# A change to a kernel

A Trainium2 kernel in raw Bass. Each change is traced through the code before it is run; then its result is given, and at the end why.

## The inputs

From the reference program:

~~~python
D_MODEL = 1024
BATCH = 1
SEQ = 256
DEPTH = 1
HEAD_DIM = 64
MIX_WIDTH = D_MODEL
FOX_WIDTH = MIX_WIDTH // 2
SB_WIDTH = MIX_WIDTH - FOX_WIDTH
N_FOX_HEADS = FOX_WIDTH // HEAD_DIM
N_SB_HEADS = SB_WIDTH // HEAD_DIM
IN_PROJ_WIDTH = 3 * FOX_WIDTH + 3 * SB_WIDTH + N_FOX_HEADS
Q_BLOCK = 128
N_MEM = 256
N_XATTN_HEADS = 4
XATTN_HEAD_DIM = D_MODEL // N_XATTN_HEADS
N_GROUPS = 4
EXPERTS_PER_GROUP = 4
N_EXPERTS = N_GROUPS * EXPERTS_PER_GROUP
TOP_K_IN_GROUP = 2
D_FF_EXPERT = D_MODEL // 4
EPS = 1e-6
DEPTH_2 = 2
GRID_W = 64
CTX_LEN = 256
F_GROUPS = 4
F_GROUP_DIM = D_MODEL // 16
F_WIDTH = F_GROUPS * F_GROUP_DIM
M_HEADS = 4
M_HEAD_DIM = 3 * D_MODEL // 32
M_WIDTH = M_HEADS * M_HEAD_DIM
M_CHUNK = 64
K_CONV = 5
A_HEADS = 4
A_NOPE = 64
A_ROPE = 32
A_V = 3 * D_MODEL // 32
A_WIDTH = A_HEADS * A_V
Q_LORA = D_MODEL // 4
KV_LORA = D_MODEL // 8
ROPE_THETA = 10000.0
MLP_HIDDEN = 4 * D_MODEL
MIX_WIDTH_2 = F_WIDTH + M_WIDTH + A_WIDTH
_drawn_inputs = setup_inputs
def setup_inputs(seed=0):
    out = dict(first_inputs(seed))
    for name, value in second_inputs(seed + 1).items():
        if name != "x":
            out[name + "_2"] = value
    return out
def setup_inputs(seed=0):
    import zlib
    import numpy as np
    out = dict(_drawn_inputs(seed))
    spreads = {}
    factors = {'norm_fox_out': 2.827,
     'norm_sb_out': 2.868,
     'norm_xattn': 8.0,
     'norm_mem': 8.0,
     'norm_ffn': 3.016,
     'b_router_group': 64.0,
     'b_router_expert': 6.702,
     'norm_final': 2.692,
     'g_norm1_2': 8.0,
     'g_norm2_2': 4.611,
     'g_mlstm_2': 27.814,
     'g_q_norm_2': 8.0,
     'g_kv_norm_2': 8.0}
    for name, (base, spread) in spreads.items():
        noise = np.random.default_rng([zlib.crc32(name.encode()), seed]).standard_normal(out[name].shape)
        drawn = base * np.exp(spread * noise) if base else spread * noise
        out[name] = __import__('jax').numpy.asarray(drawn.astype(out[name].dtype))
    for name, factor in factors.items():
        out[name] = (out[name] * factor).astype(out[name].dtype)
    return out
~~~

## The kernel

This version passes the check below. Parts that the changes do not touch are left out, as marked.

~~~python
from contextlib import ExitStack
import numpy as np
import concourse.bass as bass
from concourse import mybir
F32 = mybir.dt.float32
F32R = mybir.dt.float32r
ALU = mybir.AluOpType
ACT = mybir.ActivationFunctionType
AX_X = mybir.AxisListType.X
P = 128
D = 1024
KT = D // P
# ... lines 13 to 29 left out
CTX, LAT, ALL = slice(0, T), slice(T, 2 * T), slice(0, 2 * T)
# ... lines 31 to 46 left out
_COLS = [("ones", 128), ("g_mix", 8), ("g_mem", 8), ("eps", 1), ("tiny", 1), ("c16", P), ("b_forget", 1), ("ident", 128),
         ("nones", 128), ("ntri", 128), ("m_le", 512), ("m_ge", 514), ("cdsd", 256), ("cn", 512), ("sn", 512),
         ("cos", 256), ("sin", 256), ("rot", 96), ("w4", 8), ("g_xattn", 8), ("g_ffn", 8), ("g_fin1", 8), ("g_fox", 4),
         ("g_sb", 4), ("b_route", 1), ("b_mod", 192), ("g_fin2", 8)]
# ... lines 51 to 62 left out
N_LCOLS = 1408
NORM_LIST = [("mix", 4, 2), ("mem", 4, 2), ("fox", 2, 2), ("sb", 2, 2), ("xattn", 4, 2), ("ffn", 4, 2), ("ctx", 4, 2),
# ... lines 65 to 74 left out
for _i, (_name, _steps, _halves) in enumerate(NORM_LIST):
    NORM[_name], STEPS[_name], HALVES[_name] = _i, _steps, _halves
# ... lines 77 to 101 left out
def value_count(name, step):
    return V_AT[name] + (_HEAD_STEPS.index(step) if name.startswith("y_") else step) + 1
def normed(name):
    if name == "xattn":
        return JOBS.emptied(JOBS.number("xq", 3))
# ... lines 107 to 110 left out
    return "norm_out", OUT_NORMS.index(name) + 1
NG = 4
EG = NE // NG
# ... lines 114 to 127 left out
for _e in range(N_CROWD + 1):
    if _e < N_CROWD:
        GU.append(S_MOE + len(MOE_ORDER))
        MOE_ORDER += [(1 + _e // EG, 6 * (_e % EG) + _j) for _j in range(4)]
# ... lines 132 to 134 left out
    else:
        DN.append(S_MOE + len(MOE_ORDER))
        MOE_ORDER += [(1 + (_e - 1) // EG, 6 * ((_e - 1) % EG) + 4 + _j) for _j in range(2)]
assert len(MOE_ORDER) == N_MOE
N_MOD = 48
MOD_QK = 6
# ... lines 141 to 152 stand in the diff
        UNITS += [(f"mctx{_l}", h, None) for h in range(MH)]
    UNITS += [(f"mlat{_l}", h, q) for h in range(MH) for q in range(TB)]
UNIT0 = {}
for _i, _u in enumerate(UNITS):
    UNIT0.setdefault(_u[0], _i)
class Jobs:
    def __init__(self):
        self.first, self.engines, self.counted = {}, [], []
    def add(self, phase, count, engine, counted=True):
        self.first[phase] = len(self.engines)
        self.engines += [engine] * count
        self.counted += [counted] * count
    def number(self, phase, j=0):
        return self.first[phase] + j
    def full(self, n):
        return self.counted[: n + 1].count(True)
    def emptied(self, n):
        engine = self.engines[n]
        if engine.startswith("mlstm"):
            return "ml_sum", MH * (int(engine[-1]) + 1)
        return f"job_emptied_{engine}", self.engines[: n + 1].count(engine)
JOBS = Jobs()
for _phase, _count, _engine in [("qk", 8, "act"), ("v", 4, "act"), ("xkv", 8, "act"), ("out1", 4, "dve"),
                                ("xq", 4, "dve"), ("xo", 4, "dve")]:
    JOBS.add(_phase, _count, _engine)
JOBS.add("moe_y", 4, "dve", False)
for _l in range(NL):
    _w = 2 if _l == 0 else 1
    for _phase, _count, _engine in [("mqk", 8, "act"), ("mv", 4, "act"), ("mo", 4, "act"), ("cq", 2, "act"),
# ... lines 182 to 186 left out
        JOBS.add(f"{_phase}_{_l}", _count, _engine, _phase != "mlstm")
def build(nc, w_stream, mod_stream, c_rows, ml_dram, table_in, small_in, x_in, mem_in, ctx_in, out):
    with ExitStack() as stack:
        sems = {}
        def S(name):
            if name not in sems:
                sems[name] = stack.enter_context(nc.semaphore(name))
            return sems[name]
        base = (nc.sbuf_base + 31) // 32 * 32
        top = [0]
        def at(name, shape, off, dtype=F32):
            n = int(np.prod(shape[1:]))
            return nc.alloc_sbuf_tensor_at(name, list(shape), dtype, offset=base + 4 * off)
# ... lines 200 to 204 left out
        lw = at("lw", [P, N_LCOLS], lw_at)
# ... lines 206 to 222 left out
        modv = at("modv", [P, 192], take(192))
        gmod = at("gmod", [P, 2 * NL, 16], take(64))
        macc = at("macc", [P, 8], take(16))
# ... lines 226 to 232 left out
        w0 = take(16464)
        assert base + 4 * top[0] <= nc.sbuf_top, (base + 4 * top[0], nc.sbuf_top)
# ... lines 235 to 241 left out
        spent = at("spent", [P, 4, T], w0 + 12288)
# ... lines 243 to 292 left out
        pair = [stack.enter_context(nc.psum_tensor(f"pair{i}", [P, 1024], F32)) for i in range(4)]
        bank = [pair[i // 2][:, 512 * (i % 2):512 * (i % 2) + 512] for i in range(8)]
        uh_f32 = at("uh_f32", [P, KT, 2 * T], uh_at)
        late_slot = [at("mod_w0", [P, 1024], lw_at), at("mod_w1", [P, 1024], sq_at + 2048)]
        late_c = at("mod_c", [P, 2, 1024], rows_at + 512)
        mod_w = [[uh_f32[:, 4 * k:4 * k + 4, CTX] for k in range(2)], [late_slot[k][:, :] for k in range(2)]]
# ... lines 299 to 305 stand in the diff
        def tab(name, rows=P):
            a, n = COL[name]
            return table[0:rows, a:a + n]
        def ltab(name):
            a, n = LCOL[name]
            return lw[:, a:a + n]
# ... lines 312 to 314 left out
        rt_bank = bank[JOBS.number("moe_y", 3) % 4]
        gate_banks = [bank[6], bank[JOBS.number("moe_y", 2) % 4]]
        turn_banks = [bank[JOBS.number("moe_y", 0) % 4], bank[JOBS.number("moe_y", 1) % 4], bank[6], bank[7]]
# ... lines 318 to 328 left out
        def crowd(g):
            return slice((g - 1) * P, g * P)
        TRI = [(0, 0), (1, 1), (0, 1)]
        def tri(c):
            return slice(c * P, (c + 1) * P)
        def sm_parts(i):
            kind, _, q = UNITS[i]
            if kind == "fox":
                return [slice(0, P), slice(P, 3 * P)]
            return [slice(0, T), slice(T, 2 * T)] if q is None else [slice(0, 512)]
# ... lines 339 to 342 left out
        class Chain:
            def __init__(self, eng, name):
                self.eng, self.sem, self.n, self.more = eng, S(name), 0, None
            def link(self, ins):
                ins.then_inc(self.sem, 1)
                self.n += 1
                self.eng.wait_ge(self.sem, self.n if self.more is None else self.more + self.n)
            def loop(self, i, per):
                self.start, self.per, self.more = self.n, per, i * per
            def end(self, turns):
                assert self.n - self.start == self.per, (self.n - self.start, self.per)
                self.n, self.more = self.start + self.per * turns, None
        def full(eng, phase, j=0):
            n = JOBS.number(phase, j)
            eng.wait_ge(S("job_full"), JOBS.full(n))
            return bank[n % 4]
        def emptied(ins, engine):
            ins.then_inc(S(f"job_emptied_{engine}"), 1)
        def wait_emptied(eng, phase, j):
            sem, count = JOBS.emptied(JOBS.number(phase, j))
            eng.wait_ge(S(sem), count)
        def lin_cols(l):
            return ALL if l == 0 else LAT
        def mlb(l, i):
            return JOBS.number(f"mlstm_{l}", i) % 4
        def ml_pair(l, h):
            return pair[mlb(l, 2 * (h % 2)) // 2][:, :].rearrange("p (d t) -> p d t", d=2)
        ML_STEPS = [(h, kb) for h in range(MH) for kb in range(4)]
        def ml_span(l, kb, d):
            if kb < 2:
                lo = P if (kb, d) == (1, 0) else 0
                return slice(lo, 512) if l == 0 else LAT
            return (slice(T, 512), slice(T, T + P), slice(T + P, 512), slice(T, 512))[2 * (kb - 2) + d]
# ... lines 376 to 384 left out
        rb_head = [[lw[:, 0:1024].rearrange("p (d t) -> p d t", d=2), ml[:, 0:2, :]],
# ... lines 386 to 392 left out
        def _(sp):
            for t in range(4):
                sp.dma_start(res[:, 2 * t:2 * t + 2, LAT], x_in[:, 2 * t:2 * t + 2, :]).then_inc(S(f"x_in{t}"), 16)
            sp.dma_start(table[:, 0:N_EARLY], table_in[:, 0:N_EARLY]).then_inc(S("early_in"), 16)
            for s in range(RING):
# ... lines 398 to 404 stand in the diff
            def pieces(lo, hi):
                head = min(hi, -(-lo // RING) * RING)
                for n in range(lo, head):
                    piece(n % RING, w_stream[n], n + 1 - RING)
                with sp.Fori(head // RING, hi // RING) as i:
# ... lines 410 to 415 left out
            for t, (g, j) in enumerate(MOE_ORDER):
                if g and len(at_group) == 1 or not at_group:
                    sp.wait_ge(S("moe_first"), 1 + len(at_group))
                    for k in (range(1) if not at_group else range(1, NG)):
                        lo = CROWD_AT if k else S_MOE
                        at_group.append(sp.value_load(first_i[0:1, k:k + 1], min_val=lo,
# ... lines 422 to 425 left out
            for t in range(4):
                sp.wait_ge(S("fin2_tile"), 2 * t + 2)
                sp.dma_start(out[:, 2 * t:2 * t + 2, :], res[:, 2 * t:2 * t + 2, LAT]).then_inc(S("stored"), 16)
            sp.wait_ge(S("stored"), 64)
        @block.gpsimd
        def _(pool):
# ... lines 432 to 436 left out
            def load_c(dst):
                for k in range(2):
                    src = c_all[:, k * 1024:(k + 1) * 1024].to_broadcast([P, 1024])
                    if len(dst[k].shape) == 3:
                        src = src.rearrange("p (a b) -> p a b", a=4)
                    pool.dma_start(dst[k], src).then_inc(S("mod_c_in"), 16)
            def load_w(dst, g, first):
                if g >= first + 2:
                    pool.wait_ge(S("mod_used"), g - 1)
                src = mod_stream[g]
                if len(dst.shape) == 3:
                    src = src.rearrange("p (a b) -> p a b", a=4)
                pool.dma_start(dst, src).then_inc(S(f"mod_in{g % 2}"), 16)
            load_c(qk_c)
            for g in range(MOD_QK):
                load_w(qk_w[g % 2], g, 0)
            pool.wait_ge(S("u_v"), normed("mem")[1])
            pool.dma_start(res[:, :, CTX], ctx_in).then_inc(S("ctx_in"), 16)
            pool.wait_ge(S("job_full"), JOBS.full(JOBS.number("v", 3)))
            load_c(fox_c)
            for g in range(MOD_QK, MOD_QK + len(MOD_FOX)):
# ... lines 458 to 465 stand in the diff
                cols = lin_cols(l)
                pool.dma_start(rb(l, h, k, cols), ml_dram[l, :, h, cols].rearrange("(o d) t -> o d t", o=1)
                               .to_broadcast([P, 2, cols.stop - cols.start])).then_inc(S(f"rb_in{h}_{k}"), 16)
            for l in range(NL):
                cols = lin_cols(l)
# ... lines 471 to 477 left out
                pool.wait_ge(S("job_full"), JOBS.full(JOBS.number(f"va_{l}", 3)))
# ... lines 479 to 492 left out
                    for q in range(4):
                        for dst, src in ((uh, yfh), (ul, yfl)):
                            pool.tensor_copy(dst[MD:P, 4 * j + q, cols],
                                             src[32 * q:32 * q + 32, j, cols]).then_inc(S("y_moved"), 1)
# ... lines 497 to 504 stand in the diff
        def _(act):
            ch = Chain(act, "act_step")
            hi_at = [0]
            hi_end = [S_MOE]
# ... lines 509 to 532 left out
            def root(name, p, n, width, dst=None, eps=None):
                i = NORM[name]
                act.wait_ge(S("norm_ms"), i + 1)
                if i and name not in ("ctx", "n1_0", "fin1"):
                    sem, count = normed(NORM_LIST[i - 1][0])
                    act.wait_ge(S(sem), count)
# ... lines 539 to 542 left out
            def round_u(name, i, parts, ready=None):
                sem, count = ready or ("u_v", value_count(name, i))
                act.wait_ge(S(sem), count)
# ... lines 546 to 572 left out
            def log1p_rows(src, dst, sem_in, count, sem_out):
                act.wait_ge(S(sem_in), count)
# ... lines 575 to 586 left out
            for s in range(8):
# ... lines 588 to 590 left out
                emptied(act.activation(qk[:, 2 * s:2 * s + 2, :], b[:, :].rearrange("p (a t) -> p a t", a=2), ACT.Copy,
# ... lines 592 to 599 left out
            for s in range(4):
# ... lines 601 to 604 left out
                emptied(act.activation(v1[:, :, s * T:(s + 1) * T], b[:, :].rearrange("p (a t) -> p a t", a=2),
                                       ACT.Copy), "act")
            for i in range(NF + 1):
                if i < NF:
# ... lines 609 to 611 left out
                    if i == 0:
                        act.wait_ge(S("mod_used"), MOD_QK)
                    dst = kx[:, 2 * i:2 * i + 2, :] if i < 4 else vx[:, :, (i - 4) * T:(i - 3) * T]
                    emptied(act.activation(dst, b[:, :].rearrange("p (a t) -> p a t", a=2), ACT.Copy), "act")
# ... lines 616 to 642 left out
            def added_squares(name, phase, first, hi, v):
                for t in range(4):
                    split(first + 2 * t + 1 + AHEAD)
# ... lines 646 to 649 left out
                split(first + 8 + AHEAD)
# ... lines 651 to 703 left out
            def crowd_out(g):
                act.wait_ge(S("crowd_y"), g)
                act.activation(xgh[:, :, crowd(g)], pair[3][:, :].rearrange("p (f t) -> p f t", f=KT),
# ... lines 707 to 723 left out
            def round_ctx(k):
                round_u("c1_0", k, [(uh[:, k, CTX], uv[:, k, CTX], modv[:, 2 * k + 1:2 * k + 2])])
            def weighted_square(t):
                wait_emptied(act, "moe_y", t)
# ... lines 728 to 746 left out
            def round_mod(l, k2):
                first = l * 48 + (0 if k2 == 0 else 24)
                name = f"n{k2 + 1}_{l}"
                for k in range(KT):
                    parts = []
                    for which, cols in ((0, LAT), (1, CTX)):
                        if which and (k2 == 1 and l == NL - 1 or k2 == 0 and l == 0):
                            continue
                        c = 2 * (first + k) + which
                        parts.append((uh[:, k, cols], uv[:, k, cols], modv[:, c:c + 1]))
                    round_u(name, k, parts)
            for l in range(NL):
# ... lines 759 to 764 left out
                for j in range(8):
# ... lines 766 to 781 left out
                    emptied(last, "act")
                split(p0 + 11 + AHEAD)
                for j in range(4):
                    b = full(act, f"mv_{l}", j)
                    emptied(act.activation(mv[:, j, :, 0:MD], b[:, 0:384].rearrange("p (h d) -> p h d", h=MH), ACT.Copy),
                            "act")
# ... lines 788 to 799 stand in the diff
                    emptied(act.activation(cq[:, j, cols], b[:, 0:n], ACT.Copy), "act")
                split(p0 + 18 + AHEAD)
                b = full(act, f"ckv_{l}", 0)
                emptied(act.activation(ckv[:, :], b[:, :], ACT.Copy), "act")
                wait_emptied(act, f"ckv_{l}", 0)
# ... lines 805 to 809 left out
                for j in range(2):
                    split(p0 + 19 + j + AHEAD)
                    b = full(act, f"pf_{l}", j)
                    emptied(act.activation(pf[:, j, cols], b[:, 0:n], ACT.Copy), "act")
# ... lines 814 to 819 left out
                def spectrum(s, phase):
                    sc = slice(cols.start + s * T, cols.start + (s + 1) * T)
                    for ft in range(2):
# ... lines 823 to 827 left out
                        emptied(last, "act")
# ... lines 829 to 838 left out
                for h in range(MH):
                    b = full(act, f"uq_{l}", h)
                    emptied(act.activation(qa[:, h, cols], b[0:MD, 0:n], ACT.Copy, scale=MD ** -0.5), "act")
                for h in range(MH):
                    b = full(act, f"kn_{l}", h)
                    emptied(act.activation(ka[0:64, h, :], b[0:64, :], ACT.Copy), "act")
                for j in range(4):
                    b = full(act, f"va_{l}", j)
                    emptied(act.activation(va[:, j, :], b[:, 0:384], ACT.Copy), "act")
# ... lines 848 to 853 left out
                def round_y(i):
# ... lines 855 to 857 left out
                    else:
                        j = i - MH
                        round_u(f"y_{l}", i, [(yfh[:, j, cols], yf[:, j, cols], None)],
                                JOBS.emptied(JOBS.number(f"fy1_{l}" if l == 0 else f"fy0_{l}", j)))
# ... lines 862 to 917 left out
                for half, name in enumerate("ab"):
                    pu = p0 + N_IN2 + N_OUT2 + half * 32
                    b0, f0 = JOBS.number(f"up{name}_{l}"), JOBS.full(JOBS.number(f"up{name}_{l}"))
                    h0 = (2 * l + half) * MC
                    split(pu + AHEAD - 1)
                    with act.Fori(0, MC // 4) as i:
                        for j in range(4):
# ... lines 925 to 931 left out
                            act.wait_ge(S("job_emptied_act"),
                                        i * 4 + (JOBS.emptied(b0)[1] + j))
                            act.activation(v, r, ACT.Square)
                            act.activation(hh[:, bass.ds(i * 4 + j, 1), 0:n].rearrange("p a b -> p (a b)"), r,
# ... lines 936 to 938 left out
                    if half == 0:
                        with act.Fori(0, 4) as i:
                            split_turn(i, 4, pd, AHEAD, AHEAD + 3)
                    else:
                        nxt = "n1_1" if l == 0 else "fin2"
                        turns = 4 if l < NL - 1 else 3
                        b1 = JOBS.emptied(JOBS.number(f"dnb_{l}"))[1]
                        def down_squares(i, fixed=None):
                            for j in range(2):
# ... lines 948 to 950 left out
                                src = res[:, bass.ds(i * 2 + j, 1), c] if fixed is None else res[:, 2 * fixed + j, c]
# ... lines 952 to 964 left out
        def _(pe):
# ... lines 966 to 972 left out
            def claim(phase, j=0):
                n = JOBS.number(phase, j)
                if n >= 4:
                    sem, count = JOBS.emptied(n - 4)
                    pe.wait_ge(S(sem), count)
# ... lines 978 to 997 left out
            def turn_over(count, b):
                for _ in range(count):
# ... lines 1000 to 1032 left out
            def linear(phase, j, n, cols, first=0, ready=None, src=(uh, ul)):
                b = bank[JOBS.number(phase, j) % 4] if first else claim(phase, j)
                for m in range(first, 2):
# ... lines 1036 to 1042 left out
            def linears(phase, n, cols, ready, src=(uh, ul)):
# ... lines 1044 to 1046 left out
                linear(phase, 1, n + 2, cols, first=1, src=src)
# ... lines 1048 to 1055 left out
            def token_major(phase, j, n, c0):
                b = claim(phase, j)
                for p in range(2):
                    parts(n + p)
                    for tb in range(TB):
                        for k in range(4):
                            t = slice(c0 + tb * P, c0 + (tb + 1) * P)
# ... lines 1063 to 1084 left out
            def scores(i):
# ... lines 1086 to 1089 left out
                if kind == "fox":
                    r = slice((h % 2) * HD, (h % 2) * HD + HD)
# ... lines 1092 to 1122 left out
            def weighted(i):
# ... lines 1124 to 1128 left out
                if kind == "fox":
                    r = slice((h % 2) * HD, (h % 2) * HD + HD)
# ... lines 1131 to 1162 left out
            for h in range(NF + 3):
                if h < NF:
# ... lines 1165 to 1170 left out
                    r = slice((h % 2) * HD, (h % 2) * HD + HD)
# ... lines 1172 to 1176 left out
                    if h == 1:
                        wait_emptied(pe, "xkv", 6)
                        turn_over(12, JOBS.number("xkv", 6) % 4)
# ... lines 1180 to 1192 left out
                if h >= 3:
# ... lines 1194 to 1199 left out
                    r = slice((g % 2) * HD, (g % 2) * HD + HD)
# ... lines 1201 to 1212 left out
            linear("out1", 1, S_OUT + 2, LAT, first=1)
            for s in range(2, 4):
                linear("out1", s, S_OUT + 2 * s, LAT)
            linears_by_two("xq", S_XQ, slice(0, T), "xattn", lambda: norm("xattn", P, T), (xh, xl))
# ... lines 1217 to 1229 left out
            y0 = JOBS.number("moe_y")
            y_banks = [claim("moe_y", j) for j in range(4)]
            few_rows(S_RT, rt_bank, slice(0, T), "ffn", (fh, fl), lambda: norm("ffn", P, T)).then_inc(S("rt_logits"), 1)
# ... lines 1233 to 1238 left out
            def turn_tokens(c):
                if c == 3:
                    pe.wait_ge(S("norm_rstd"), NORM["ffn"] + 1)
                for j in range(4):
                    f, tok = 4 * (c % 2) + j, slice(c // 2 * P, c // 2 * P + P)
# ... lines 1244 to 1334 left out
            def crowd_down(e):
                g, first = 1 + e // EG, e % EG == 0
                pe.wait_ge(S("crowd_lo"), e + 1)
                if first and g > 1:
                    pe.wait_ge(S("crowd_y_lo"), g - 1)
                for m in range(2):
                    parts(DN[e] + m)
                    x = slice(m * P, (m + 1) * P)
                    for c in range(2):
                        last = prod_t(bank[6 + c], DN[e] + m, c * 512, 512, hidh[:, e % 2, x], hidl[:, e % 2, x],
                                      first and m == 0, e % EG == EG - 1 and m == 1)
# ... lines 1346 to 1365 left out
            pe.wait_ge(S("crowd_y_lo"), 3)
# ... lines 1367 to 1370 left out
            for l in range(NL):
# ... lines 1372 to 1383 left out
                if l == 0:
# ... lines 1385 to 1388 left out
                    def half(ready, cc, j, k):
# ... lines 1390 to 1393 left out
                    for j in range(3):
                        outs[j] = (outs[j][0](),) + outs[j][1:]
                        for k in range(3):
                            half("c1_0", CTX, j, k)
                    for k in range(3, KT):
                        if k == 5:
                            norm("n1_0", P, T)
                        for j in range(3):
                            half("c1_0", CTX, j, k)
                    for k in range(KT):
                        for j in range(3):
                            if k == KT - 1 and j:
                                begun.append(p0 - 1 + j)
                            last = half("n1_0", LAT, j, k)
# ... lines 1408 to 1419 left out
                for s in range(4):
                    parts(p0 + 8 + s)
                    for tb in range(4):
                        for k in range(2):
                            t = slice(tb * P, (tb + 1) * P)
# ... lines 1425 to 1548 left out
                early = [bank[JOBS.number(f"out_{l}", m) % 4] for m in range(2)]
# ... lines 1550 to 1568 left out
                for half, name in enumerate("ab"):
                    pu = p0 + N_IN2 + N_OUT2 + half * 32
                    b0 = JOBS.number(f"up{name}_{l}")
                    e_dve, e_act = JOBS.emptied(b0 - 1)[1], JOBS.emptied(b0)[1]
                    if half == 0:
# ... lines 1574 to 1580 left out
                    with pe.Fori(1 if half == 0 else 0, MC // 4) as i:
# ... lines 1582 to 1590 left out
                    b0 = JOBS.number(f"dn{name}_{l}")
                    e_dve, e_act = JOBS.emptied(b0)[1], JOBS.emptied(b0 - 1)[1]
                    ready = 2 + MC * (2 * l + half)
# ... lines 1594 to 1608 left out
        def _(dve):
# ... lines 1610 to 1613 left out
            def lo_part(s, count):
                dve.wait_ge(S("w_hi"), count)
# ... lines 1616 to 1654 left out
            def norm_tiles(name, src, gain, cols, scols, first=0, k=KT):
                g = tab(gain)
                steps = []
                for j in range(k):
                    t = first + j
# ... lines 1660 to 1683 left out
            def out_of(i):
                kind, h, q = UNITS[i]
                dve.wait_ge(S("sm_o"), i + 1)
                if kind == "fox":
                    r = slice((h % 2) * HD, (h % 2) * HD + HD)
# ... lines 1689 to 1706 left out
            def dot(l, k, which, out, spent_to):
                dve.tensor_tensor_reduce(out=spent_to, in0=mod_w[l][k], in1=mod_c[l][which], scale=1.0, scalar=0.0,
                                         op0=ALU.mult, op1=ALU.add, accum_out=out)
            def mod_last(l, k, which, out):
                return dve.tensor_tensor_reduce(out=mod_w[l][k], in0=mod_w[l][k], in1=mod_c[l][which], scale=1.0,
                                                scalar=0.0, op0=ALU.mult, op1=ALU.add, accum_out=out)
            def mod_tiles(n, spent_to):
                for _ in range(n):
                    g = mod_at[0]
                    k = g % 2
# ... lines 1717 to 1724 stand in the diff
                                                        scalar=0.0, op0=ALU.mult, op1=ALU.add,
                                                        accum_out=modv[:, 2 * g + which:2 * g + which + 1])
                    last.then_inc(S("mod_used"), 1)
                    mod_at[0] += 1
            for s in range(8):
# ... lines 1730 to 1734 left out
                if s >= 5:
                    mod_tiles(1, spent[:, :, :])
# ... lines 1737 to 1739 left out
            for s in range(MOD_QK - 3):
                mod_tiles(1, spent[:, :, :])
# ... lines 1742 to 1757 left out
            for i in range(NF + 2):
# ... lines 1759 to 1762 left out
                if i in MOD_FOX:
                    mod_tiles(1, spent[:, :, :])
                if i >= 2:
                    out_of(i - 2)
            for h in range(NF + 3):
# ... lines 1768 to 1779 left out
                if h >= 3:
                    g = h - 3
                    r = slice((g % 2) * HD, (g % 2) * HD + HD)
# ... lines 1783 to 1796 left out
            def query(s):
                b = full(dve, "xq", s)
                dve.wait_ge(S("norm_rstd"), NORM["xattn"] + 1)
                emptied(stt(qx[:, 2 * s:2 * s + 2, :], b[:, :].rearrange("p (a t) -> p a t", a=2), 256 ** -0.5,
                            rstd[:, 0:T].rearrange("p (a t) -> p a t", a=1).to_broadcast([P, 2, T]), ALU.mult,
                            ALU.mult), "dve")
            def add_to_res(phase, name, first, mods, gain, hi, lo, v):
                for s in range(4):
                    split(first + 2 * s + AHEAD)
                    if s < mods:
                        mod_tiles(1, spent[:, :, :])
                    b = full(dve, phase, s)
                    r = res[:, 2 * s:2 * s + 2, LAT]
                    emptied(tt(r, b[:, :].rearrange("p (a t) -> p a t", a=2), r, ALU.add), "dve")
                    dve.wait_ge(S("job_emptied_dve"), JOBS.emptied(JOBS.number(phase, s))[1])
                    for k in (2 * s, 2 * s + 1):
                        ts(v[:, k, :], res[:, k, LAT], tab(gain)[:, k:k + 1], None, ALU.mult).then_inc(S("u_v"), 1)
                    if s < 3:
                        split(first + 2 * s + 1 + AHEAD)
# ... lines 1816 to 1820 left out
                split(first + 7 + AHEAD)
            add_to_res("out1", "xattn", S_OUT, MOD_OUT, "g_xattn", xh, xl, xv)
            for s in range(4):
                split(S_XQ + 2 * s + AHEAD)
                if s < MOD_XQ:
                    mod_tiles(1, spent[:, :, :])
# ... lines 1827 to 1938 left out
            dve.wait_ge(S("mod_used"), MOD_MOE)
            ch.link(tt(modv[:, 0:32], modv[:, 0:32], tab("b_mod")[:, 0:32], ALU.add))
            ch.link(stt(gmod[:, 0, :], modv[:, 16:32], 1.0, tab("g1_0"), ALU.add, ALU.mult))
# ... lines 1942 to 1944 left out
            dve.memset(modv[:, 2 * N_MOD:4 * N_MOD], 0.0).then_inc(S("macc_out"), 1)
# ... lines 1946 to 1961 left out
            for a in range(N_UNIT):
# ... lines 1963 to 1972 left out
                mod_tiles(MOD_UNIT[a], spent[:, :, :])
# ... lines 1974 to 1985 left out
            def crowd_out(g):
                dve.wait_ge(S("crowd_y_hi"), g)
                tt(xgl[:, :, crowd(g)], pair[3][:, :].rearrange("p (f t) -> p f t", f=KT), xgh[:, :, crowd(g)].bitcast(F32),
                   ALU.subtract).then_inc(S("crowd_y_lo"), 1)
            for e in range(N_CROWD):
                g = 1 + e // EG
                split(GU[e] + 3 + AHEAD)
                dve.wait_ge(S("crowd_silu"), e + 1)
                stt(eg[:, e % 2, :], bank[4 + e % 2][:, T:2 * T], slots[:, g - 1, e % EG:e % EG + 1], eg[:, e % 2, :],
                    ALU.mult, ALU.mult).then_inc(S("crowd_v"), 1)
                if e + 1 < N_CROWD:
# ... lines 1997 to 2012 stand in the diff
            def ctx_rest(k):
                rest("c1_0", k, [(ul[:, k, CTX], uv[:, k, CTX], uh[:, k, CTX], modv[:, 2 * k + 1:2 * k + 2])])
            dve.wait_ge(S("norm_rstd"), NORM["ctx"] + 1)
            ctx_tile(0)
# ... lines 2017 to 2021 left out
            for s in range(4):
                dve.wait_ge(S("moe_down"), s + 1)
                b = bank[JOBS.number("moe_y", s) % 4]
                r = res[:, 2 * s:2 * s + 2, LAT]
                emptied(tt(r, b[:, :].rearrange("p (a t) -> p a t", a=2), r, ALU.add), "dve")
# ... lines 2027 to 2031 left out
                add_square("n1_0", t, P, 512)
            ctx_tile(5)
            ctx_tile(6)
            ctx_rest(5)
# ... lines 2036 to 2046 stand in the diff
            def norm_mod(l, k2):
                g = gmod[:, 2 * l + k2, :]
                first = l * 48 + (0 if k2 == 0 else 24)
                off = 0 if (k2 == 0 or l == 0) else T
                steps = []
                for k in range(KT):
                    vals, lows = [], []
                    for which, cols in ((0, LAT), (1, CTX)):
                        if which and (off or k2 == 0 and l == 0):
                            continue
                        if k2 == 0 and l == 0:
# ... lines 2058 to 2061 left out
                        c = 2 * (first + k) + which
                        lows.append((ul[:, k, cols], uv[:, k, cols], uh[:, k, cols], modv[:, c:c + 1]))
                    steps.append((vals, lows))
                norm(f"n{k2 + 1}_{l}", steps)
            for l in range(NL):
# ... lines 2067 to 2072 left out
                def gate_bias(d):
                    dve.wait_ge(S("ml_g_full"), l + 1)
                    ri, rf = slice(32 * d, 32 * d + MH), slice(64 + 32 * d, 64 + 32 * d + MH)
# ... lines 2076 to 2081 left out
                def gate_rows(d):
# ... lines 2083 to 2085 left out
                    if d == 0:
                        runs = [(slice(0, 512), False)]
                    else:
                        runs = [(slice(255, None, -1), False), (slice(511, 255, -1), True)]
# ... lines 2090 to 2101 left out
                def conv(j):
                    wait_emptied(dve, f"mqk_{l}", j)
                    segs = slice(0, 2) if (l == 0 or j >= 4) else slice(1, 2)
# ... lines 2105 to 2112 left out
                for j in range(16):
                    split(p0 + j + AHEAD)
                    if j < 2:
                        gate_bias(j)
                    if 2 <= j < 10:
                        conv(j - 2)
                    if j in (11, 13):
                        gate_rows((j - 11) // 2)
# ... lines 2121 to 2128 stand in the diff
                                ALU.mult).then_inc(S("fin1_tile"), 1)
                split(p0 + 18 + AHEAD)
                if l == 0:
                    add_squares("cq_0", 512)
                split(p0 + 20 + AHEAD)
# ... lines 2134 to 2140 left out
                for h in range(MH + 1):
# ... lines 2142 to 2146 left out
                    emptied(tt(o, o, t1, ALU.add), "dve")
                dve.wait_ge(S("job_emptied_dve"), JOBS.emptied(JOBS.number(f"rot_{l}", MH))[1])
# ... lines 2149 to 2167 left out
                def args(h, kb):
# ... lines 2169 to 2172 left out
                    for d in range(2):
                        if kb >= 2:
                            dve.wait_ge(S("ml_e"), 2 * (t - 2) + d + 1)
                        w = slice(0, T) if (kb, d) == (0, 1) else slice(kb % 2 * P, kb % 2 * P + P)
                        o = kb // 2 * T
                        a = rb(l, h, kb % 2, slice(o + w.start, o + w.stop))[:, d, :]
# ... lines 2179 to 2189 left out
                def head_quot(h):
# ... lines 2191 to 2200 left out
                    first = hden[:, 0, q0:4].rearrange("p (q o) -> p q o", o=1).to_broadcast([P, nq, MD])
                    ch.link(tt(hq[:, q0:4, :], sums[:, 0, q0:4, 0:MD], first, ALU.mult))
# ... lines 2203 to 2230 left out
                def gated(l, m, b, chunk):
                    for which, cc in ((1, CTX), (0, LAT)):
                        if l and which:
                            continue
                        c = 2 * (l * 48 + 8 * chunk + m) + which
# ... lines 2236 to 2241 stand in the diff
                    emptied(gated(l, m, b, 2), "dve")
                    if m >= 2 + l:
                        add_square(f"n2_{l}", m - 1 - l, P, n)
                for m in range(KT - 1 - l, KT):
                    add_square(f"n2_{l}", m, P, n)
# ... lines 2247 to 2250 left out
                        dve.memset(small[:, 94 + j:95 + j], 0.0).then_inc(S("hid_lo"), 1)
                for half, name in enumerate("ab"):
                    pu = p0 + N_IN2 + N_OUT2 + half * 32
                    h0 = (2 * l + half) * MC
                    split(pu + AHEAD - 1)
# ... lines 2256 to 2270 stand in the diff
                    def late_two(i, j):
                        g = g0 + 16 + j
                        dve.wait_ge(S(f"mod_in{j}"), i * 16 + 16 * (g // 2 + 1))
                        dve.wait_ge(S("mod_used"), i * 2 + g)
                        if j == 0:
                            dve.wait_ge(S("macc_out"), i + (kept + 4))
                        dot(1, j, 1, macc[:, 2 * j + 1:2 * j + 2], pair[2][:, :])
                        mod_last(1, j, 0, macc[:, 2 * j:2 * j + 1]).then_inc(S("mod_used"), 1)
                    def late_two_keep(i):
                        dve.wait_ge(S("mod_used"), i * 2 + (g0 + 18))
                        dve.tensor_copy(modv[:, bass.ds(i * 4 + (2 * N_MOD + 16 * half), 4)],
                                        macc[:, 0:4]).then_inc(S("macc_out"), 1)
                    with dve.Fori(0, MC // 4) as i:
                        for j in range(4):
                            split_turn(i, 4, pu, j + AHEAD, j + AHEAD)
                            dve.wait_ge(S("hid_hi"), i * 4 + (h0 + j + 1))
                            d = bass.ds(i * 4 + j, 1)
                            tt(hl[:, d, 0:n].rearrange("p a b -> p (a b)"), sq[:, 2 + j % 2, 0:n],
                               hh[:, d, 0:n].rearrange("p a b -> p (a b)").bitcast(F32),
                               ALU.subtract).then_inc(S("hid_lo"), 1)
                            if l == 0:
# ... lines 2292 to 2297 stand in the diff
                    b0, f0 = JOBS.number(f"dn{name}_{l}"), JOBS.full(JOBS.number(f"dn{name}_{l}"))
                    if nxt:
                        dve.wait_ge(S("hid_lo"), 2 + MC * (2 * l + half + 1))
                        ch.link(dve.memset(sq[:, 3, :], 0.0))
                    ends = nxt and l == NL - 1
                    def down_turn(i, fixed=None):
                        for j in range(2):
                            dve.wait_ge(S("job_full"), i * 2 + (f0 + j))
                            for which, cc in ((1, CTX), (0, LAT)):
# ... lines 2307 to 2311 left out
                                if fixed is None:
                                    r = res[:, bass.ds(i * 2 + j, 1), cc].rearrange("p a b -> p (a b)")
                                    gate = modv[:, bass.ds(i * 4 + c, 1)]
                                else:
                                    r = res[:, 2 * fixed + j, cc]
                                    gate = modv[:, 4 * fixed + c:4 * fixed + c + 1]
# ... lines 2318 to 2336 left out
                    elif nxt:
# ... lines 2338 to 2342 left out
                        dve.wait_ge(S("macc_out"), 1 + 16)
                        mod_bias(1)
                        for j in range(2):
                            dve.wait_ge(S("job_full"), f0 + 6 + j)
                            emptied(gated(0, 6 + j, bank[(b0 + j) % 4], 5), "dve")
# ... lines 2348 to 2359 left out
def pack(inputs):
# ... lines 2361 to 2392 left out
    for l in range(NL):
# ... lines 2394 to 2407 left out
        for half in range(2):
            slots += fm(f["w_up_2"][l], half * FF // 2, (half + 1) * FF // 2) + list(wd[half])
    assert len(slots) == N_PIECES
# ... lines 2411 to 2414 left out
    assert stream.shape == (N_PIECES + N_MOE, P, PIECE), stream.shape
# ... lines 2416 to 2441 left out
    for axis in range(2):
        pos = (t // 64 if axis == 0 else t % 64).astype(np.float32)
        for half in range(2):
            for i in range(nf):
                r = axis * 16 + half * 8 + i
                ang[r] = pos * freqs[i]
                other = axis * 16 + (1 - half) * 8 + i
                rot[64 + other, 64 + r] = -1.0 if half == 0 else 1.0
# ... lines 2450 to 2466 left out
    mods = np.stack([f["w_mod_2"][l][:, t * P:(t + 1) * P].T for l, t in MOD_ORDER])
    small = np.zeros((NL, P, N_LCOLS), np.float32)
    bm = f["b_mod_2"].reshape(NL * 48, P).transpose(1, 0)
    put("b_mod", np.stack([bm, bm], 2))
    for l in range(NL):
        for k2 in (1, 2):
            g = cols_of(f[f"g_norm{k2}_2"][l])
            put(f"g{k2}_{l}", np.stack([g, g], 2))
# ... lines 2475 to 2479 left out
        for i, row in enumerate((0, 64, 32, 96)):
# ... lines 2481 to 2502 left out
~~~

## The check

Each version is built for the chip and then run in the instruction-level simulator with its race detector on. The run must end, and the outputs must be finite and agree with the reference within bounds. A version can fail by a data race, a semaphore race, a deadlock, NaN or inf, wrong values, a read of memory that it has not written, or a refusal by the build. The simulator fills memory that was never written with NaN and refuses most reads of bytes that still belong to an earlier tile.

## Change 1, to the kernel above

~~~diff
--- before.py
+++ after.py
@@ -141,12 +141,16 @@
 MOD_FOX = range(0, 8)
 MOD_OUT, MOD_XQ, MOD_XO = 1, 3, 0
 MOD_MOE = MOD_QK + len(MOD_FOX) + MOD_OUT + MOD_XQ + MOD_XO
-MOD_UNIT = (0, 1, 1, 1, 1, 1, 1, 1)
-MOD_CROWD = (1, 2, 2, 2, 2, 2, 2, 2, 2, 2, 2, 2)
-assert MOD_MOE + sum(MOD_UNIT) + sum(MOD_CROWD) == N_MOD
-MOD_ORDER = [(0, t) for t in range(N_MOD)]
-for _h in range(2):
-    MOD_ORDER += [(1, t) for t in range(16 + 16 * _h, 32 + 16 * _h)] + [(1, t) for t in range(8 * _h, 8 * _h + 8)]
+MOD_UNIT = (0, 1, 1, 1, 1, 1, 1, 0)
+MOD_IN = MOD_MOE + sum(MOD_UNIT)
+MOD_LATE = MOD_IN + 16
+MOD_STAGES = (0, MOD_QK, MOD_QK + len(MOD_FOX), MOD_IN, MOD_LATE)
+assert MOD_STAGES[3:] == (24, 40)
+MOD_ORDER = [(0, t) for t in range(MOD_LATE)]
+for _i in range(4):
+    for _j in range(2):
+        MOD_ORDER += [(1, 16 + 4 * _i + 2 * _j), (1, 17 + 4 * _i + 2 * _j), (0, MOD_LATE + 2 * _i + _j)]
+MOD_ORDER += [(1, t) for t in range(8)] + [(1, t) for t in range(32, 48)] + [(1, t) for t in range(8, 16)]
 UNITS = [("fox", h, None) for h in range(NF)] + [("xat", h, None) for h in range(NX)]
 for _l in range(NL):
     if _l == 0:
@@ -299,7 +303,12 @@
         mod_c = [[uv[:, 4 * k:4 * k + 4, CTX] for k in range(2)], [late_c[:, k, :] for k in range(2)]]
         fox_w = [uh_f32[:, 4 * k:4 * k + 4, LAT] for k in range(2)]
         fox_c = [uv[:, 4 * k:4 * k + 4, LAT] for k in range(2)]
+        in_c = at("in_c", [P, 2, 1024], w0 + 11856)
+        in_w = [at("in_w0", [P, 1024], w0 + 13904)[:, :], late_slot[0][:, :]]
+        in_spent = at("in_spent", [P, 1024], w0 + 10832)
         def mod_buffers(g):
+            if g >= MOD_IN:
+                return in_w[g % 2], [in_c[:, k, :] for k in range(2)]
             if g < MOD_QK:
                 return qk_w[g % 2], qk_c
             return (fox_w[g % 2], fox_c) if g < MOD_QK + len(MOD_FOX) else (mod_w[0][g % 2], mod_c[0])
@@ -398,7 +407,6 @@
                 sp.dma_start(ring[:, s, :], w_stream[s]).then_inc(S(f"piece_in{s}"), 16)
             sp.dma_start(table[:, N_EARLY:], table_in[:, N_EARLY:]).then_inc(S("table_in"), 16)
             sp.dma_start(res[:, :, CTX], mem_in).then_inc(S("mem_in"), 16)
-            sp.dma_start(lw[:, :], small_in[0]).then_inc(S("lw_in0"), 16)
             def piece(s, src, made):
                 sp.wait_ge(S("w_lo"), made)
                 sp.dma_start(ring[:, s, :], src).then_inc(S(f"piece_in{s}"), 16)
@@ -458,8 +466,18 @@
                 load_w(fox_w[g % 2], g, 0)
             pool.wait_ge(S("job_full"), JOBS.full(JOBS.number("xkv", 7)))
             load_c(mod_c[0])
-            for g in range(MOD_QK + len(MOD_FOX), N_MOD):
+            for g in range(MOD_QK + len(MOD_FOX), MOD_IN):
                 load_w(mod_w[0][g % 2], g, 0)
+            pool.wait_ge(S("crowd_y_lo"), 3)
+            load_w(in_w[1], MOD_IN + 1, MOD_IN)
+            sem, count = JOBS.emptied(JOBS.number("moe_y", 3))
+            pool.wait_ge(S(sem), count)
+            load_c([in_c[:, k, :] for k in range(2)])
+            load_w(in_w[0], MOD_IN, MOD_IN)
+            for g in range(MOD_IN + 2, MOD_LATE):
+                load_w(in_w[g % 2], g, MOD_IN)
+            pool.wait_ge(S("mod_used"), MOD_LATE)
+            pool.dma_start(lw[:, :], small_in[0]).then_inc(S("lw_in0"), 16)
             def row_load(l, h, k):
                 if l == 0 and h == 3:
                     pool.wait_ge(S("ml_e"), 8)
@@ -497,8 +515,8 @@
                 if l + 1 < NL:
                     pool.wait_ge(S("job_full"), JOBS.full(JOBS.number(f"out_{l}", 0)))
                     load_c(mod_c[l + 1])
-                    for g in range((l + 1) * N_MOD, (l + 2) * N_MOD):
-                        load_w(mod_w[l + 1][g % 2], g, (l + 1) * N_MOD)
+                    for g in range(MOD_LATE, 2 * N_MOD):
+                        load_w(mod_w[l + 1][g % 2], g, MOD_LATE)
                     pool.wait_ge(S("mod_used"), (l + 2) * N_MOD)
                     pool.dma_start(lw[:, :], small_in[l + 1]).then_inc(S(f"lw_in{l + 1}"), 16)
         @block.scalar
@@ -788,12 +806,16 @@
                 for j in range(4):
                     split(p0 + 12 + j + AHEAD)
                     b = full(act, f"mo_{l}", j)
+                    if l == 0 and j == 2:
+                        act.wait_ge(S("mod_used"), MOD_IN + 11)
                     emptied(act.activation(mo[:, j, cols], b[0:MD, 0:n], ACT.Sigmoid), "act")
                 for j in range(8):
                     cc = cols if j < 4 else ALL
                     act.wait_ge(S("conv_sum"), 8 * l + j + 1)
                     act.activation(qc[:, j, cc], qc[:, j, cc], ACT.Silu).then_inc(S("conv_done"), 1)
                 act.preload_act_table_set("natural_log_exp_and_others")
+                if l == 0:
+                    act.wait_ge(S("mod_used"), MOD_LATE)
                 for j in range(2):
                     split(p0 + 16 + j + AHEAD)
                     b = full(act, f"cq_{l}", j)
@@ -1717,8 +1739,8 @@
                     dve.wait_ge(S(f"mod_in{k}"), 16 * (g // 2 + 1))
                     if g:
                         dve.wait_ge(S("mod_used"), g)
-                    if g in (0, MOD_QK, MOD_QK + len(MOD_FOX)):
-                        dve.wait_ge(S("mod_c_in"), 32 if g == 0 else 64 if g == MOD_QK else 96)
+                    if g in MOD_STAGES:
+                        dve.wait_ge(S("mod_c_in"), 32 * (MOD_STAGES.index(g) + 1))
                     w, c = mod_buffers(g)
                     for which in (1, 0):
                         last = dve.tensor_tensor_reduce(out=w if which == 0 else spent_to, in0=w, in1=c[which], scale=1.0,
@@ -1997,16 +2019,14 @@
                     split(GU[e + 1] + AHEAD - 1)
                 if g > 1 and e % EG == 0:
                     crowd_out(g - 1)
-                mod_tiles(MOD_CROWD[e] // 2, spent[:, :, :])
                 split((GU[e + 1] + 1 if e + 1 < N_CROWD else DN[e - 1] + 1) + AHEAD)
                 dve.wait_ge(S("crowd_hi"), e + 1)
                 tt(hidl[:, e % 2, :], bank[4 + e % 2][:, 0:T], hidh[:, e % 2, :].bitcast(F32),
                    ALU.subtract).then_inc(S("crowd_lo"), 1)
-                mod_tiles(MOD_CROWD[e] - MOD_CROWD[e] // 2, spent[:, :, :])
             split(S_L + AHEAD - 1)
             crowd_out(3)
             dve.wait_ge(S("macc_out"), 1)
-            dve.wait_ge(S("mod_used"), N_MOD)
+            dve.wait_ge(S("mod_used"), MOD_IN)
             def ctx_tile(k):
                 stt(uv[:, k, CTX], res[:, k, CTX], gmod[:, 0, 2 * k + 1:2 * k + 2], rstd[:, T:2 * T], ALU.mult,
                     ALU.mult).then_inc(S("u_v"), 1)
@@ -2036,11 +2056,10 @@
             ctx_tile(7)
             ctx_rest(6)
             ctx_rest(7)
-            def mod_bias(l):
-                m0 = 32 if l == 0 else 0
-                m = modv[:, 2 * N_MOD * l + m0:2 * N_MOD * (l + 1)]
-                ch.link(tt(m, m, tab("b_mod")[:, 2 * N_MOD * l + m0:2 * N_MOD * (l + 1)], ALU.add))
-                for k2 in range(2 * l == 0, 2):
+            def mod_bias(l, first=0, last=N_MOD, gains=range(2)):
+                m = slice(2 * (N_MOD * l + first), 2 * (N_MOD * l + last))
+                ch.link(tt(modv[:, m], modv[:, m], tab("b_mod")[:, m], ALU.add))
+                for k2 in gains:
                     c = 2 * (l * 48 + 8 + 24 * k2)
                     ch.link(stt(gmod[:, 2 * l + k2, :], modv[:, c:c + 16], 1.0, tab(f"g{k2 + 1}_{l}"),
                                 ALU.add, ALU.mult))
@@ -2121,8 +2140,10 @@
                     if l == 0 and j == 1:
                         add_squares("fin1", 512)
                     if l == 0 and j == 10:
-                        mod_bias(0)
+                        mod_bias(0, 16, MOD_IN, ())
                         dve.wait_ge(S("norm_rstd"), NORM["fin1"] + 1)
+                    if l == 0:
+                        mod_tiles(1, in_spent[:, :] if j < 11 else pair[3][:, :])
                     if l == 0 and 10 <= j < 14:
                         for k in (2 * j - 20, 2 * j - 19):
                             stt(res[:, k, LAT], res[:, k, LAT], tab("g_fin1")[:, k:k + 1], sq[:, 2, 0:T], ALU.mult,
@@ -2236,6 +2257,9 @@
                         src = b[:, cc] if l == 0 else b[:, 0:T]
                         last = stt(res[:, m, cc], src, modv[:, c:c + 1], res[:, m, cc], ALU.mult, ALU.add)
                     return last
+                if l == 0:
+                    dve.wait_ge(S("mod_used"), MOD_LATE)
+                    mod_bias(0, MOD_IN, MOD_LATE, (1,))
                 for m in range(KT):
                     split(p0 + N_IN2 + min(m, KT - 2) + AHEAD)
                     b = full(dve, f"out_{l}", m)
@@ -2256,15 +2280,31 @@
                     g0 = N_MOD + 24 * half
                     kept = 1 + 8 * half
                     def late_one(i, j):
-                        g = g0 + j
+                        if half == 0:
+                            t, turn, g = j + j // 2, 6, MOD_LATE + j + j // 2
+                        else:
+                            t, turn, g = j, 4, g0 + j
                         if half == 0 and j == 0:
-                            dve.wait_ge(S("mod_c_in"), 128)
-                        dve.wait_ge(S(f"mod_in{j % 2}"), i * 32 + 16 * (g // 2 + 1))
+                            dve.wait_ge(S("mod_c_in"), 32 * len(MOD_STAGES))
+                        dve.wait_ge(S(f"mod_in{t % 2}"), i * (8 * turn) + 16 * (g // 2 + 1))
                         if j == 0:
                             dve.wait_ge(S("macc_out"), i + kept)
-                        mod_last(1, j % 2, 0, macc[:, j:j + 1]).then_inc(S("mod_used"), 1)
+                        mod_last(1, t % 2, 0, macc[:, j:j + 1]).then_inc(S("mod_used"), 1)
+                        if half == 0 and j % 2:
+                            late_gate(i, j // 2)
+                    def late_gate(i, j):
+                        t = 3 * j + 2
+                        g = MOD_LATE + t
+                        dve.wait_ge(S(f"mod_in{t % 2}"), i * 48 + 16 * (g // 2 + 1))
+                        dve.wait_ge(S("mod_used"), i * 6 + g)
+                        dot(1, t % 2, 1, macc[:, 2 * j + 5:2 * j + 6], pair[2][:, :])
+                        mod_last(1, t % 2, 0, macc[:, 2 * j + 4:2 * j + 5]).then_inc(S("mod_used"), 1)
                     def late_one_keep(i):
-                        dve.wait_ge(S("mod_used"), i * 4 + (g0 + 4))
+                        if half == 0:
+                            dve.wait_ge(S("mod_used"), i * 6 + (MOD_LATE + 6))
+                            dve.tensor_copy(modv[:, bass.ds(i * 4 + 2 * MOD_LATE, 4)], macc[:, 4:8])
+                        else:
+                            dve.wait_ge(S("mod_used"), i * 4 + (g0 + 4))
                         dve.tensor_copy(modv[:, bass.ds(i * 8 + (2 * N_MOD + 32 + 32 * half), 8)]
                                         .rearrange("p (a b) -> p a b", b=2)[:, :, 0:1],
                                         macc[:, 0:4].rearrange("p (a b) -> p a b", b=1)).then_inc(S("macc_out"), 1)
@@ -2292,6 +2332,9 @@
                                 late_one(i, j)
                         if l == 0:
                             late_one_keep(i)
+                    if l == 0 and half == 0:
+                        dve.wait_ge(S("macc_out"), 1 + 4)
+                        mod_bias(0, MOD_LATE, N_MOD, ())
                     lo_at[0] = pu + MC + AHEAD
                     pd = pu + MC
                     nxt = ("n1_1" if l == 0 else "fin2") if half else None
~~~

### Trace

1. Hunks in order.
   - Constants: MOD_UNIT loses one tile, MOD_CROWD goes, MOD_STAGES and a new MOD_ORDER appear.
   - Buffers: in_c at w0+11856, in_w0 at w0+13904, in_w1 = late_slot[0] (the lw bytes), in_spent at w0+10832.
   - SP no longer loads lw for layer 0. Pool loads tiles 24 to 39 in a new stage, then lw (lw_in0). The late loads start at 40.
   - ACT: waits on mod_used at mo j == 2 and before cq.
   - DVE: mod_c_in waits by stage, no tiles in the crowd loop, 16 tiles in the layer-0 projection loop, mod_bias in parts, late gate tiles in the half-0 up loop, and macc[4:8].

2. Counts. MOD_MOE = 6+8+1+3+0 = 18, and sum(MOD_UNIT) = 6, so MOD_IN = 24 and MOD_LATE = 40. MOD_STAGES[3:] is (24, 40), so the assertion holds. MOD_ORDER has 40 + 24 + 8 + 16 + 8 = 96 entries. Layer 0 has 0..39 plus 40..47. Layer 1 has 16..31, 0..7, 32..47 and 8..15. Each tile occurs once.

3. Does the c row wait name the right total? Each load_c adds 32 in two DMAs. The stages are qk 32, fox 64, mod_c[0] 96, in 128, late 160. `32 * (MOD_STAGES.index(g) + 1)` gives 128 for g = 24, and `32 * len(MOD_STAGES)` gives 160. These are full totals, which is what the Trainium skill's DMA page requires for landed data.

4. Pool issues tile 25 before tile 24. They use mod_in1 and mod_in0 respectively. Tile 25 waits on 16*(12+1) = 208 on mod_in1, its 13th load. Tile 24 waits on 208 on mod_in0, also the 13th. Could tile 23 still be in flight on mod_in1? Pool first waits for crowd_y_lo 3, and DVE issues crowd_out(3) after it consumed tile 23 in the unit loop. Closed. From g = 26, load_w waits for mod_used g-1 = 25, which means tile 24 is consumed and its slot is free. For g = 39 it waits for 38, tile 37 in the same slot.

5. Bytes of the stage. in_spent is w0+10832..11856, in_c 11856..13904, in_w0 13904..14928, inside the 16464 taken. spent (w0+12288..13312) overlaps in_c. DVE last writes spent in the unit loop, long before job_emptied for moe_y 3, which pool waits for. Operands of mod_tiles are all [P, 1024] with an SBUF or PSUM output, so the shapes agree. The users of these words that sit in left-out lines cannot be seen.

6. Who writes in_spent next? ACT waits `MOD_IN + 11` = 35 before mo j == 2. DVE uses in_spent for loop j = 0..10, tiles 24..34, and tile 34 brings mod_used to 35. From j = 11 the scratch is pair[3]. Before cq ACT waits for 40, so in_c and in_w0 are dead by then. The offsets of mo, cq and ckv are left out, but the two waits match a 1024-word boundary within mo and then cq.

7. Do the ACT waits close a cycle? At mo j = 2 ACT has issued splits up to p0+14+AHEAD. DVE must finish j = 10, which needs p0+10+AHEAD, conv(7) with the mqk jobs already emptied, and fin1's rstd. Before cq ACT has issued split p0+15+AHEAD, and DVE j = 15 needs exactly that. gate_rows at j = 11 and 13 needs whatever log rows ACT makes, and that call is not printed. An ACT call after ckv would already have required pieces up to p0+18 while DVE stood at j = 11. No cycle shows.

8. lw now arrives only after mod_used 40, at j = 15. Does anything read it sooner? The waits on lw_in0 are left out. The printed sizes help: a 256 by 384 query up-projection is 2*384 = 768 columns per partition, and 128 by 640 for keys and values is 640, together 1408 = N_LCOLS. The gate projection seems to use a streamed piece, from `begun.append(p0 - 1 + j)` with three outputs starting at p0-1. So lw plausibly holds weights for uq, kn and va only, after ckv. The lw load overwrites in_w1 after tile 39 is consumed.

9. Pool now stays in this stage until j = 15. The printed following work is row loads and the va_0 wait, all later. Lines 471 to 477 are not shown.

10. pair[3] from j = 11: crowd_out(3) on DVE and ACT has read it before moe_y ends. The job banks are 0 to 3. cq's squares and norm come after the loop on DVE, and fin1's rstd was waited for at j = 10. Any gate transposes in banks 6 and 7 are unprinted. A PE access there during j = 11..15 would collide, as the PSUM page warns. Nothing printed shows one.

11. mod_bias. At j = 10 it biases modv 32:48 (tiles 16 to 23, the gate of the out projection); mod_used 24 was waited for earlier. Before the out loop, after mod_used 40, it biases 48:80 and makes gmod 1 from 64:80, tiles 32 to 39. The n2 norm uses both later; ACT sees them behind u_v. After the half-0 up loop, `macc_out` 1+4 = 5 is waited for and 80:96 is biased, before the down turns read gate chunk 5. Every slice is biased once.

12. Late loop, half 0, trip 0: late_one j = 0,1,2,3 gives t = 0,1,3,4. late_gate gives t = 2 after j = 1 and t = 5 after j = 3. The order is 40..45, matching MOD_ORDER. g = 42 waits on mod_in0 for 16*22 = 352, its 22nd load, and on mod_used 42. Trip 3: g = 58..63; tile 60 waits 144+352 = 496 = 16*31, correct. The keep waits for 18+46 = 64. late_two then starts at g = 64, mod_used 64.
    Half 1: g0 = 72 with turn 4 is the old arithmetic.

13. macc. Gate j = 0 fills columns 4 and 5, j = 1 fills 6 and 7, latent then context; the copy puts them at 80+4i..83+4i, tiles 40+2i and 41+2i. The last trip ends at 95. The copy of 4:8 has no increment of its own, but the following DVE copy raises macc_out, and ACT/DVE queues are strict FIFO. The next trip waits for macc_out i+1 before rewriting. macc has eight columns.

14. pair[2] is now written in the up loop by the gate dots. The up jobs sit in banks 0 to 3. hid_hi already requires the n2 norm to be complete, so its statistics bank is idle. The repeated dot writes are separated by mod_used waits: the gate waits for i*6+g, and late_two for its predecessor.

15. Weighing: all printed counts agree. The riskiest new accesses are the in_* buffers over the w0 region and pair[3] from j = 11. The first is closed on the far side by ACT's `MOD_IN + 11` and `MOD_LATE` waits and on the near side by pool's moe_y 3 wait. The residue is an unseen user of those words or banks (a race), or an early reader of lw (a deadlock). The forecast is a pass.

Verdict before the run: it passes the check (chance of passing: 77 in 100).

### Result

The version passed the check. It also gave the right result on a Trainium2 chip.

## Why change 1 passed

A near version failed with a data race:

~~~text
RaceCondition: Single-core race (core 0)
WRITE(mo_111) without proper synchronization with prior op WRITE(in_spent_128) which is DVE instruction #753, but this WRITE is only synchronized with DVE instructions through #747.
Prior Instruction I-12675 : DVE TENSOR_TENSOR_REDUCE wait:S[mod_used]>=33 out=[dt.float32@in_spent_128_set:[[1024, 128], [1, 1024]], dt.float32@modv_64_set+67:[[192, 128], [1, 1]]] in=[dt.float32@mod_w0_123_set:[[1024, 128], [1, 1024]], dt.float32@in_c_126_set+1024:[[2048, 128], [1, 1024]], 0, 1] isa_opcode=174 verify=True op_name=TENSOR_TENSOR_REDUCE rd1_en=True subdim=0 shape=CustomDveShape.TTSS imm2=0.0 row=1 perf_max=0 stateful=False 
[cut]
~~~

From that version to this one:

~~~diff
--- before.py
+++ after.py
@@ -306,5 +306,5 @@
         in_c = at("in_c", [P, 2, 1024], w0 + 11856)
         in_w = [at("in_w0", [P, 1024], w0 + 13904)[:, :], late_slot[0][:, :]]
-        in_spent = at("in_spent", [P, 1024], w0 + 9808)
+        in_spent = at("in_spent", [P, 1024], w0 + 10832)
         def mod_buffers(g):
             if g >= MOD_IN:
@@ -807,4 +807,6 @@
                     split(p0 + 12 + j + AHEAD)
                     b = full(act, f"mo_{l}", j)
+                    if l == 0 and j == 2:
+                        act.wait_ge(S("mod_used"), MOD_IN + 11)
                     emptied(act.activation(mo[:, j, cols], b[0:MD, 0:n], ACT.Sigmoid), "act")
                 for j in range(8):
~~~

The new stage borrows words near the layer-0 projection outputs, so the scratch `in_spent` is the easiest thing to break. DVE writes it for j = 0 to 10, tiles 24 to 34. ACT fills `mo` at its own pace, and the full bank of `mo` job 0 does not cover tile 33's scratch write. The rule, shown by code and message together, is that a writer on another engine must wait until the last scratch write is complete.

Before `mo` job j == 2, ACT now waits for `MOD_IN + 11` = 35, which tile 34 supplies. From j = 11 the scratch is `pair[3]`. The wait for `MOD_LATE` = 40 guards `in_c` and `in_w0` before `cq`.

In the near version `in_spent` began at `w0 + 9808` and the wait was missing. The message pairs `WRITE(mo_111)` with tile 33's write: it waits for `mod_used` 33, reads `in_c` at +1024 and accumulates into `modv` column 67 = 2*33+1. ACT was synchronized only through #747, not #753.

The move by 1024 words likely lifts the scratch off the `mo` blocks of jobs 0 and 1 onto those of 2 and 3, where the wait stands. The offset of `mo` is not printed. Either edit alone was not run.

The trace in hindsight. The forecast was right. Step 6 looked at the right place: tile 34 brings `mod_used` to 35, exactly what ACT awaits before `mo` job 2.

Step 6 inferred the `mo` boundary from unprinted offsets; the near message confirms that `mo` does share words with the scratch placed at 9808. Step 8 guessed the contents of `lw` from sizes, and steps 7, 9, 10 and 14 rested partly on left-out lines. The simulator pass settles the doubts about a deadlock, an early `lw` reader and a race on `pair[3]` for that check; the chip run separately gave the right result.

To carry over. When a scratch buffer is laid over words that another engine later fills, find the last scratch write and check that the filling engine is ordered behind its completion (by its own count or a later compute count of the same engine, say) before the first block that overlaps it.
